# A change to a kernel

A Trainium2 kernel in raw Bass. Each change is traced through the code before it is run; then its result is given, and at the end why.

## The inputs

From the reference program:

~~~python
D_MODEL = 1024
BATCH = 1
SEQ = 1024
DEPTH = 1
MEM_LEN = 256
HEAD_DIM = 64
EPS = 1e-6
N_LRU_HEADS = 6
D_LRU = N_LRU_HEADS * HEAD_DIM
CONV_WIDTH = 4
LRU_C = 8.0
N_SWA_HEADS = 6
N_SWA_KV = 2
SWA_GROUP = N_SWA_HEADS // N_SWA_KV
D_SWA = N_SWA_HEADS * HEAD_DIM
D_SWA_KV = N_SWA_KV * HEAD_DIM
WINDOW = 128
BLOCK = 128
N_MEM_HEADS = 4
D_MEM = N_MEM_HEADS * HEAD_DIM
D_MIX = D_LRU + D_SWA + D_MEM
D_IN = 2 * D_LRU + D_SWA + 2 * D_SWA_KV + D_MEM
N_EXPERTS = 32
TOP_K = 4
D_FF = D_MODEL
SWIGLU_ALPHA = 1.702
SWIGLU_LIMIT = 7.0
MOE_BLOCK = 128
kernel_name = "hymba_style_rglru_swa_sink_mem_moe"
_drawn_inputs = setup_inputs
def setup_inputs(seed: int = 0) -> dict:
    key = jax.random.key(seed)
    ks = jax.random.split(key, 32)
    f32 = jnp.float32
    L = DEPTH
    def nrm(k, shape, scale):
        return jax.random.normal(k, shape, f32) * scale
    def gain(k, shape):
        return 1.0 + 0.05 * jax.random.normal(k, shape, f32)
    u = jax.random.uniform(ks[8], (L, D_LRU), f32, 0.9, 0.999)
    a0 = u ** (1.0 / LRU_C)
    lam = jnp.log(a0) - jnp.log1p(-a0)
    return {
        "x": jax.random.normal(ks[0], (BATCH, SEQ, D_MODEL), f32),
        "mem": jax.random.normal(ks[1], (BATCH, MEM_LEN, D_MODEL), f32),
        "g_mix": gain(ks[2], (L, D_MODEL)),
        "w_in": nrm(ks[3], (L, D_MODEL, D_IN), D_MODEL ** -0.5),
        "conv_w": nrm(ks[4], (L, CONV_WIDTH, D_LRU), CONV_WIDTH ** -0.5),
        "conv_b": nrm(ks[5], (L, D_LRU), 0.02),
        "lru_wa": nrm(ks[6], (L, N_LRU_HEADS, HEAD_DIM, HEAD_DIM), HEAD_DIM ** -0.5),
        "lru_ba": nrm(ks[7], (L, D_LRU), 0.02),
        "lru_wx": nrm(ks[9], (L, N_LRU_HEADS, HEAD_DIM, HEAD_DIM), HEAD_DIM ** -0.5),
        "lru_bx": nrm(ks[10], (L, D_LRU), 0.02),
        "lru_lambda": lam,
        "q_norm_swa": gain(ks[11], (L, HEAD_DIM)),
        "k_norm_swa": gain(ks[12], (L, HEAD_DIM)),
        "swa_sinks": nrm(ks[13], (L, N_SWA_HEADS), 0.5),
        "g_mem": gain(ks[14], (L, D_MODEL)),
        "w_mem_kv": nrm(ks[15], (L, D_MODEL, 2 * D_MEM), D_MODEL ** -0.5),
        "q_norm_mem": gain(ks[16], (L, HEAD_DIM)),
        "k_norm_mem": gain(ks[17], (L, HEAD_DIM)),
        "g_out_lru": gain(ks[18], (L, D_LRU)),
        "g_out_swa": gain(ks[19], (L, D_SWA)),
        "g_out_mem": gain(ks[20], (L, D_MEM)),
        "w_out": nrm(ks[21], (L, D_MIX, D_MODEL), D_MIX ** -0.5),
        "g_ffn": gain(ks[22], (L, D_MODEL)),
        "w_router": nrm(ks[23], (L, D_MODEL, N_EXPERTS), D_MODEL ** -0.5),
        "b_router": nrm(ks[24], (L, N_EXPERTS), 0.01),
        "w1": nrm(ks[25], (L, N_EXPERTS, D_MODEL, 2 * D_FF), D_MODEL ** -0.5),
        "b1": nrm(ks[26], (L, N_EXPERTS, 2 * D_FF), 0.02),
        "w2": nrm(ks[27], (L, N_EXPERTS, D_FF, D_MODEL), D_FF ** -0.5),
        "b2": nrm(ks[28], (L, N_EXPERTS, D_MODEL), 0.02),
    }
def setup_inputs(seed=0):
    import zlib
    import numpy as np
    out = dict(_drawn_inputs(seed))
    spreads = {}
    factors = {'lru_ba': 6.807, 'lru_bx': 3.945, 'swa_sinks': 6.046, 'b1': 6.773, 'b2': 7.801}
    for name, (base, spread) in spreads.items():
        noise = np.random.default_rng([zlib.crc32(name.encode()), seed]).standard_normal(out[name].shape)
        drawn = base * np.exp(spread * noise) if base else spread * noise
        out[name] = __import__('jax').numpy.asarray(drawn.astype(out[name].dtype))
    for name, factor in factors.items():
        out[name] = (out[name] * factor).astype(out[name].dtype)
    return out
~~~

## The kernel

This version passes the check below. Parts that the changes do not touch are left out, as marked.

~~~python
from contextlib import ExitStack
import concourse.bass as bass
from concourse import mybir
F32 = mybir.dt.float32
F32R = mybir.dt.float32r
F16 = mybir.dt.float16
BF16 = mybir.dt.bfloat16
I32 = mybir.dt.int32
U32 = mybir.dt.uint32
ALU = mybir.AluOpType
ACT = mybir.ActivationFunctionType
AX_X = mybir.AxisListType.X
P = 128
D = 1024
S = 1024
NT = S // P
KD = D // P
MEM = 256
DH = 64
NQ = 6
NM = 4
DL = 384
LT = DL // P
E = 32
TOPK = 4
FF = 1024
HALF = 512
EPS = 1e-6
LIMIT = 7.0
ALPHA = 1.702
PASS = 2 * P
MAXPART = S // PASS
NPASS = 50
XW = D + E
SLOT = 2048
NSLOT = 12
NPART = 2 * NSLOT
RAW = 6
SPLIT = 8
LEAD = 6
WHOLE = (8, 10)
AHEAD_OOB = 1 << 20
LRU, GATE, Q, K, V, QM = 0, 3, 6, 9, 10, 11
NCT = 13
C_GMIX, C_GMEM, C_CONVW, C_CONVB, C_BA, C_BX, C_LAM, C_QS, C_KS, C_QM, C_KM, C_GOL, C_GOS, C_GOM = (
    0, 8, 16, 28, 31, 34, 37, 40, 41, 42, 43, 44, 47, 50)
NCOL = 52
C_EPS, C_SP8, C_NSP8 = 52, 53, 56
NVEC = 10 + 8
NPOOLC = 11
NRT = 3
def hymba_layer(nc, x, mem, g_mix, w_in, conv_w, conv_b, lru_wa, lru_ba, lru_wx, lru_bx, lru_lambda,
# ... lines 53 to 55 left out
    with ExitStack() as ctx:
        def sb(name, shape, dt=F32):
            return ctx.enter_context(nc.sbuf_tensor(name, shape, dt))
        def sem(name):
            return ctx.enter_context(nc.semaphore(name))
# ... lines 61 to 63 left out
        ident = sb("ident", [P, P])
        st = sb("st", [P, 128])
        maskb = sb("maskb", [P, NT, E], BF16)
        top8 = sb("top8", [P, NT, 8])
        idx8 = sb("idx8", [P, NT, 8], U32)
        idxf = sb("idxf", [P, NT, 8])
        iota_e = sb("iota_e", [P, E])
# ... lines 71 to 78 left out
        TE, TPART, TTWO, TDBL, TALL = 0, P, 2 * P, 3 * P, 4 * P
# ... lines 80 to 88 left out
        def sb_early(name, shape, dt=F32):
            return early.enter_context(nc.sbuf_tensor(name, shape, dt))
# ... lines 91 to 96 left out
        sqtmp = ring[:, 9216:11264].rearrange("p (i t) -> p i t", i=2)
# ... lines 98 to 115 left out
        NH = 14
# ... lines 117 to 119 left out
        gate_w = sb_early("gate_w", [P, 2, LT, P])
# ... lines 121 to 125 left out
        def col(i, n=1):
            return vecs[:, i:i + n]
# ... lines 128 to 134 left out
        xrT = [uT[:, 9 + i, :].rearrange("p (k t) -> p k t", k=KD) for i in range(2)]
        lg, ex, mask, tmpe = (sqtmp[:, 1, i * NT * E:(i + 1) * NT * E].rearrange("p (t e) -> p t e", t=NT)
                              for i in range(4))
        gates, posm = (a[:, :, :].rearrange("p a b -> p (a b)")[:, 0:NT * E].rearrange("p (t e) -> p t e", t=NT)
                       for a in (km, vm))
        gatesT, b2_sb = uT[:, 11, :], uT[:, 12, :]
        b1_raw = uT[:, 0:2, :].rearrange("p a b -> p (a b)")
        b1_cols = km[:, :, :].rearrange("p a b -> p (a b)").rearrange("p (i e) -> p i e", e=E)
        early.close()
        w_hi = [sb(f"w_hi{i}", [P, 2, HALF], F32R) for i in range(SPLIT)]
        w_lo = [sb(f"w_lo{i}", [P, 2, HALF], F32R) for i in range(SPLIT)]
        xg = sb("xg", [P, 2, XW])
        onehot = sb("onehot", [P, NT, PASS], F16)
        iota_s = sb("iota_s", [P, S + PASS], F16)
        actT_f = sb("actT_f", [P, 4, P])
        b1w = sb("b1w", [P, 2 * FF], F32R)
# ... lines 151 to 159 left out
        ps = ctx.enter_context(nc.psum_tensor("ps", [P, 8, HALF], F32))
        mem_in, w_mem_in, vec_in, rt_in, wout_in, kz_in, b2_in, gbc_in = map(
            sem, "mem_in w_mem_in vec_in rt_in wout_in kz_in b2_in gbc_in".split())
# ... lines 163 to 189 left out
        op_done, op_out, h_sq, h_ms, h_root, xr_ready = map(
            sem, "op_done op_out h_sq h_ms h_root xr_ready".split())
        xt_done, xt_out, lg_done, lg_out = map(sem, "xt_done xt_out lg_done lg_out".split())
        ex_in, ex_done, mask_ready, pos_done, gates_ready, gt_done, gt_out, init_mm, init_ready = map(
            sem, "ex_in ex_done mask_ready pos_done gates_ready gt_done gt_out init_mm init_ready".split())
# ... lines 195 to 206 left out
            [sem(f"{n}{g}") for g in range(2)] for n in
            ("scattered h_free gel_ready act_ready at_done "
             "ahi_ready alo_ready combined xgt_done xhi_ready xlo_ready").split())
        vec_ps, vec_ready, lam_in, lam_exp, gw_in, rroot_ready, spread, lru_gained, kz_zero, padded = map(
            sem, "vec_ps vec_ready lam_in lam_exp gw_in rroot_ready spread lru_gained kz_zero padded".split())
        zeroed, moe_step = sem("zeroed"), sem("moe_step")
        units = [(h, LRU + c) for h in range(2) for c in range(LT)]
        units += [(h, c) for c in (K, Q, Q + 1, Q + 2, QM, QM + 1, GATE, GATE + 1, GATE + 2, V) for h in range(2)]
        upos = {u: i for i, u in enumerate(units)}
        def unit_bank(i):
            return i % 4 if units[i][1] != V else 6 + units[i][0]
        normt = [(uT[:, K, :], S, C_KS), (km[:, :, :].rearrange("p a b -> p (a b)"), 2 * MEM, C_KM)]
        normt += [(uT[:, Q + i, :], S, C_QS) for i in range(3)] + [(uT[:, QM + i, :], S, C_QM) for i in range(2)]
        norm_units = [(0, 0), (1, 0)] + [(h, n) for h in range(2) for n, (_, w, _) in enumerate(normt) if n and h < w // HALF]
        items = [(kind, b) for b in range(NT) for kind in ("swa", "mem")]
        def heads(kind):
            return NQ if kind == "swa" else NM
        def score_banks(kind):
            return [(h, h + 1) for h in range(0, heads(kind), 2)]
# ... lines 226 to 233 left out
        def whole_of(groups):
            return WHOLE if len(groups) == 1 else ()
        def next_x_bank(groups):
            return 5 if len(groups) == 1 else 4
        def ids_bank(groups):
            return 7 if len(groups) == 1 else 6
        def y_bank(groups, g, b):
            return 6 - 4 * b + g if len(groups) == 2 else 1 + 3 * b
        def counted(h, whole):
            return 3 if h % 2 == 0 and h // 2 - 1 in whole else 1
        def part(h):
            return ring[:, (h // 2 % RAW) * SLOT + (h % 2) * (SLOT // 2):(h // 2 % RAW) * SLOT + (h % 2 + 1) * (SLOT // 2)].rearrange(
                "p (k c) -> p k c", k=2)
        def pairs_apart(a):
            return a.rearrange("p k (c two) -> p k two c", two=2)
        def halves_of(a):
            return a.rearrange("p k (two c) -> p k two c", two=2)
        def slot(s):
            return ring[:, (s % RAW) * SLOT:(s % RAW + 1) * SLOT].rearrange("p (k c) -> p k c", k=4)
# ... lines 253 to 259 left out
        def load_vectors(eng, which):
            for base, k, at, n, src in vector_rows[which::2]:
                eng.dma_start(vrow[base:base + k, at:at + n], src).then_inc(vec_in, 16)
        block = ctx.enter_context(nc.Block())
        @block.sync
        def _(sp):
# ... lines 266 to 271 left out
            def load_wA(i):
                sp.dma_start(wA[i], wv[:, :, i * DL:(i + 1) * DL]).then_inc(wA_in[i], 16)
# ... lines 274 to 293 left out
            def load_slot(e, s):
                if s < 8:
                    src = w1v[bass.ds(e, 1), :, 4 * (s % 2):4 * (s % 2) + 4, HALF * (s // 2):HALF * (s // 2) + HALF]
                else:
                    src = w2v[bass.ds(e, 1), :, 2 * (s - 8):2 * (s - 8) + 2, :]
                dst = slot(s) if s < 8 else slot(s).rearrange("p (k b) c -> p k (b c)", k=2)
                sp.dma_start(dst, src.rearrange("o p k c -> (o p) k c")).then_inc(slot_in[s % RAW], 16)
            sp.wait_ge(ylru, LT)
            sp.dma_start(gbc, g_ffn.to_broadcast([P, D])).then_inc(gbc_in, 16)
            sp.wait_ge(lru_ss, 1)
            sp.wait_ge(yt_out, ytc[-1])
            sp.wait_ge(o_ss, len(items))
            for s in range(4):
                load_slot(0, s)
            sp.wait_ge(op_done, 6 * NT)
            sp.wait_ge(padded, 2)
            sp.dma_start(b2_sb[0:E, :], b2[0]).then_inc(b2_in, 16)
            sp.wait_ge(b1_zero, 1)
            for half in range(2):
                sp.dma_start(b1_raw[half * E:(half + 1) * E, :], b1[0]).then_inc(b1_in, 16)
            sp.wait_ge(ttab_ready, 1)
            for s in range(4, RAW):
                load_slot(0, s)
# ... lines 317 to 328 left out
        def _(po):
            po.memset(ident[:, :], 0.0).then_inc(pool_step, 1)
            po.memset(ones[:, :], 1.0).then_inc(pool_step, 1)
            po.memset(headcol[:, :], 0.0).then_inc(pool_step, 1)
            po.memset(band[:, :, :], 0.0).then_inc(pool_step, 1)
            po.memset(onesb[:, :], 1.0).then_inc(pool_step, 1)
            po.memset(gate_w[:, :, :, :], 0.0).then_inc(pool_step, 1)
            po.wait_ge(pool_step, 6)
            po.affine_select(out=ident[:, :], in_=ident[:, :], compare_op=ALU.not_equal, fill=1.0, base=0,
                             pattern=[[-1, P]], channel_multiplier=1).then_inc(pool_const, 1)
            for half in range(2):
                po.wait_ge(pool_const, half + 1)
                po.memset(headcol[half * DH:(half + 1) * DH, NH + half:NH + half + 1], 1.0).then_inc(pool_const, 1)
            po.wait_ge(pool_const, 3)
            po.affine_select(out=band[:, :, P:2 * P], in_=band[:, :, P:2 * P], compare_op=ALU.is_ge, fill=-1e30,
# ... lines 344 to 355 left out
            for g, w in enumerate((lru_wa, lru_wx)):
                for half in range(2):
                    po.dma_start(gate_w[half * DH:(half + 1) * DH, g, :, half * DH:(half + 1) * DH],
                                 w[0, half::2].rearrange("h i j -> i h j")).then_inc(gw_in, 16)
            po.dma_start(b_rt[:, :], b_router.to_broadcast([P, E])).then_inc(rt_in, 16)
            po.dma_start(sinkb[:, :], swa_sinks.to_broadcast([P, NQ])).then_inc(rt_in, 16)
            po.dma_start(w_rt[:, :, :], w_router[0].rearrange("(k p) c -> p k c", p=P)).then_inc(rt_in, 16)
            po.wait_ge(scaled, 3)
# ... lines 364 to 374 left out
            for c in range(LT):
# ... lines 376 to 378 left out
                po.wait_ge(lru_sq, c + 1)
                po.tensor_scalar(u, u, col(C_GOL + c), None, ALU.mult).then_inc(lru_gained, 1)
            for i in range(NT):
                po.wait_ge(xr_ready, i + 1)
# ... lines 383 to 386 left out
            po.wait_ge(xt_done, 2 * NT)
            po.memset(gatesT, 0.0).then_inc(padded, 1)
            po.memset(b2_sb, 0.0).then_inc(padded, 1)
            po.memset(b1_raw, 0.0).then_inc(b1_zero, 1)
            po.memset(xg[:, :, :], 0.0).then_inc(zeroed, 1)
# ... lines 392 to 395 left out
            po.memset(limit[:, 1, :], LIMIT + 1.0).then_inc(zeroed, 1)
            po.wait_ge(gates_ready, 1)
            po.dma_start(xrows.rearrange("(t p) c -> p t c", p=P)[:, :, D:XW], gates[:, :, :]).then_inc(gates_out, 16)
            po.wait_ge(gates_out, 16)
            none_reg, last_row = po.alloc_register("none"), po.alloc_register("last_row")
            po.reg_mov(none_reg, 0)
            def by_index(idx, g):
                return bass.IndirectOffsetOnAxis(ap=idx[:, g:g + 1], axis=0)
            def gather_x():
                po.wait_ge(zeroed, 2)
                for g in range(2):
                    po.reg_add(last_row, none_reg, S - 1)
                    po.indirect_dma_start(out=xg[:, g, :], out_offset=None, in_=xrows[:, :],
                                          in_offset=by_index(idx_next, g),
                                          bounds_check=last_row, oob_is_err=False).then_inc(xg_in, 16)
# ... lines 411 to 446 left out
        def _(act_e):
            load_vectors(act_e, 1)
            def root_of_mean(n):
                a, b = ((0, 2), (2, 6), (6, 10))[n]
                act_e.wait_ge(ms_ready, n + 1)
                act_e.activation(st[:, 32 + a:32 + b], st[:, 16 + a:16 + b], ACT.Sqrt).then_inc(rt_ready, 1)
# ... lines 453 to 472 left out
            def take_unit(i):
                h, c = units[i]
                act_e.wait_ge(in_done, i + 1)
                if i == 0:
                    act_e.wait_ge(sq_sum, 10)
                act_e.activation(uT[:, c, h * HALF:(h + 1) * HALF], ps[:, unit_bank(i), :], ACT.Copy).then_inc(in_out, 1)
# ... lines 479 to 491 left out
            def norm_square(n):
                t, w, g = normt[n]
                if n == 1:
                    act_e.wait_ge(mkv_out, 4)
                else:
                    act_e.wait_ge(in_out, upos[(1, (K, None, Q, Q + 1, Q + 2, QM, QM + 1)[n])] + 1)
                if n >= 2:
                    act_e.wait_ge(nss, n - 1)
                act_e.activation(sqtmp[:, n % 2, 0:w], t, ACT.Square).then_inc(nsq, 1)
            for i in range(8):
                take_unit(i)
# ... lines 503 to 542 left out
            def take_probs(j):
                kind, b = items[j]
                for k in range(0, heads(kind) // 2, 2):
                    act_e.wait_ge(pt_done, ytc[j] + k + 1)
                    if j:
                        act_e.wait_ge(pv_done, j)
                    act_e.activation(probsT[:, 4 * k:4 * k + 4, :], ps[:, 4, :].rearrange("p (a b) -> p a b", a=4),
                                     ACT.Copy).then_inc(pt_act, 1)
            def take_o(j):
                kind, b = items[j]
                w = heads(kind) * DH
                act_e.wait_ge(o_ready, j + 1)
                if j:
                    act_e.wait_ge(o_ss, j)
                act_e.activation(o_sq[:, 0:w], o_sb[:, j % 2, 0:w], ACT.Square,
                                 accum_out=st[:, 96 + j:97 + j]).then_inc(o_ss, 1)
# ... lines 559 to 571 left out
            for i in range(NT):
                act_e.wait_ge(op_out, 6 * i + 6)
                if i:
                    act_e.wait_ge(h_sq, i)
                act_e.activation(sqtmp[:, 0, :], xh[:, i, :], ACT.Square, accum_out=st[:, i:i + 1]).then_inc(h_sq, 1)
                act_e.wait_ge(h_ms, i + 1)
                act_e.activation(st[:, 16 + i:17 + i], st[:, 8 + i:9 + i], ACT.Sqrt).then_inc(h_root, 1)
                for m in range(2):
                    act_e.wait_ge(xt_done, 2 * i + m + 1)
                    if i >= 2:
                        act_e.wait_ge(lg_done, i - 1)
                    act_e.activation(xrT[i % 2][:, 4 * m:4 * m + 4, :],
                                     ps[:, 6, :].rearrange("p (a b) -> p a b", a=4), ACT.Copy).then_inc(xt_out, 1)
            act_e.wait_ge(ex_in, 1)
            act_e.activation(ex[:, :, :], ex[:, :, :], ACT.Exp).then_inc(ex_done, 1)
            for i in range(2):
                act_e.wait_ge(gt_done, 4 * i + 4)
                act_e.wait_ge(padded, 2)
                act_e.activation(gatesT[0:E, i * HALF:(i + 1) * HALF], ps[0:E, i, :], ACT.Copy).then_inc(gt_out, 1)
            def take_xhi(n, g, bank):
                act_e.wait_ge(xgt_done[g], n)
                act_e.activation(xT_hi[g][:, :, :], ps[:, bank:bank + 2, :].rearrange("p m (a b) -> p (m a) b", a=4),
                                 ACT.Copy).then_inc(xhi_ready[g], 1)
            act_e.wait_ge(op_done, 6 * NT)
            act_e.wait_ge(w_used, SPLIT)
            act_e.preload_act_table(ACT.Gelu_apprx_sigmoid)
            for s in range(LEAD):
                act_e.wait_ge(slot_in[s // 2], 16)
                act_e.activation(halves_of(w_hi[s][:, :, :]), pairs_apart(part(s)), ACT.Copy).then_inc(hi_ready, 1)
            act_e.wait_ge(ttab_ready, 1)
            take_xhi(1, 0, 4)
# ... lines 603 to 607 left out
            act_e.activation(b1w[:, :].rearrange("p (j two c) -> p j two c", j=4, two=2),
                             b1_raw.rearrange("p (j c two) -> p j two c", j=4, two=2), ACT.Copy).then_inc(b1_hi, 1)
            act_e.wait_ge(init_out, 16 * NT)
            total = act_e.value_load(ttab[0:1, TALL:TALL + 1], min_val=1, max_val=NPASS)
            with act_e.Fori(0, total) as p:
# ... lines 613 to 617 left out
                def body(groups):
                    whole = whole_of(groups)
                    def split_hi(s):
                        if s in whole:
                            return
                        act_e.wait_ge(slot_in[s % RAW], p32 + 16 * (s // RAW + 1))
                        for h in (2 * s, 2 * s + 1):
                            act_e.wait_ge(w_used, p24 + (h + 1 - (SPLIT if s - SPLIT // 2 in whole else 0)))
                            hi, raw = w_hi[h % SPLIT][:, :, :], part(h)
                            if s % NSLOT < 8:
                                hi, raw = halves_of(hi), pairs_apart(raw)
                            act_e.activation(hi, raw, ACT.Copy).then_inc(hi_ready, counted(h, whole))
                    def gelu(j):
                        for g in groups:
                            act_e.wait_ge(h_free[g], pieces[g] + (j + 3))
                            if j >= 2:
                                act_e.wait_ge(act_ready[g], pieces[g] + (j - 1))
                            act_e.activation(gel[:, g, j % 2, :], hm[:, g, j % 2, 0:HALF // 2],
                                             ACT.Gelu_apprx_sigmoid).then_inc(gel_ready[g], 1)
                    def take_ahi(j):
                        if j and len(groups) == 2:
                            for f in range(2):
                                act_e.wait_ge(act_ready[f], pieces[f] + (j + 1))
                                act_e.activation(actT[:, 0, :, 2 * j + f, :],
                                                 act[:, f, j % 2, :].rearrange("p (g t) -> p g t", g=2),
                                                 ACT.Copy).then_inc(ahi_ready[f], 1)
                            return
                        for g in groups:
                            act_e.wait_ge(at_done[g], pieces[g] + (j + 1))
                            act_e.activation(actT_f[:, j:j + 2, :] if 8 + j in whole else actT_hi[g][:, 2 * j:2 * j + 2, :],
                                             ps[:, 7 - g, 0:256].rearrange("p (a b) -> p a b", a=2),
                                             ACT.Copy).then_inc(ahi_ready[g], 1)
                    def combine(b):
                        if b == 0:
                            act_e.wait_ge(idxcur_ready, p + 1)
                            act_e.wait_ge(gate_copied, p + 1)
                            act_e.wait_ge(y_half, p + 1)
                        else:
                            act_e.wait_ge(w_used, p24 + (SPLIT + NPART))
                        for g in groups:
                            act_e.activation(y[:, g, b * HALF:(b + 1) * HALF], ps[:, y_bank(groups, g, b), :], ACT.Copy,
                                             scale=gate_cur[:, g:g + 1]).then_inc(combined[g], 1)
# ... lines 660 to 683 left out
        def _(pe):
# ... lines 685 to 688 left out
            def bank_of_transposes():
                n = tb[0]
                tb[0] += 1
                if n >= 4:
                    pe.wait_ge(tr_out, n - 3)
                return 4 + n % 4
# ... lines 695 to 702 left out
            def x_transposes(h):
                pe.wait_ge(scaled, 2 + h)
                for k in range(KD):
                    b = bank_of_transposes()
                    for t in range(4):
                        m = pe.transpose(ps[:, b, t * P:(t + 1) * P], xs[:, t, k * P:(k + 1) * P], ident[:, :])
                    m.then_inc(tr_done, 1)
# ... lines 710 to 749 left out
            def gate_products(c):
                pe.wait_ge(conv_done, c + 1)
                pe.wait_ge(gw_in, 64)
                if c == 0:
                    pe.wait_ge(tr_out, 20)
                else:
                    pe.wait_ge(gate_act, 4 * c)
                for g in range(2):
                    for h in range(2):
                        pe.matmul(ps[:, 4 + 2 * g + h, :], gate_w[:, g, c, :], lru_s[:, 0, h * HALF:(h + 1) * HALF],
                                  start=True, stop=True).then_inc(gate_mm, 1)
            def norm_sum(n):
                t, w, g = normt[n]
                if n == 0:
                    pe.wait_ge(pool_const, NPOOLC)
                    pe.wait_ge(gate_act, 4 * LT)
                pe.wait_ge(nsq, n + 1)
                for h in range(w // HALF):
                    m = pe.matmul(ps[0:NH, 4 + h, :], headcol[:, NH - 2 * n:2 * NH - 2 * n],
                                  sqtmp[:, n % 2, h * HALF:(h + 1) * HALF],
                                  start=n == 0, stop=n == len(normt) - 1)
                m.then_inc(nss, 1)
            def norm_spread(u):
                h, n = norm_units[u]
                pe.wait_ge(rroot_ready, h + 1)
                if u >= 4:
                    pe.wait_ge(normed, u - 3)
                pe.matmul(ps[:, 4 + u % 4, :], headrow[:, 2 * n:2 * n + 2, :].rearrange("p a b -> p (a b)"),
                          rroot[:, h * HALF:(h + 1) * HALF], start=True, stop=True).then_inc(spread, 1)
# ... lines 779 to 845 left out
            def transpose_o(j):
                kind, b = items[j]
                pe.wait_ge(o_ready, j + 1)
                if j:
                    pe.wait_ge(yt_out, ytc[j])
                for t in range(heads(kind) // 2):
                    m = pe.transpose(ps[:, 7, t * P:(t + 1) * P], o_sb[:, j % 2, t * P:(t + 1) * P], ident[:, :])
                m.then_inc(yt_done, 1)
# ... lines 854 to 878 left out
            def project(i):
                kk = 0
                for g, tiles in enumerate(groups):
                    for half in range(2):
                        if i:
                            pe.wait_ge(op_out, 6 * (i - 1) + 2 * g + half + 1)
                        for n, c in enumerate(tiles):
                            m = pe.matmul(ps[:, 2 * g + half, :], uT[:, c, i * P:(i + 1) * P],
                                          w_out_sb[:, kk + n, half * HALF:(half + 1) * HALF],
                                          start=n == 0, stop=n == len(tiles) - 1)
                        m.then_inc(op_done, 1)
                    kk += len(tiles)
            def route(i):
# ... lines 892 to 900 left out
                if i:
                    pe.wait_ge(lg_out, i)
                for k in range(KD):
                    m = pe.matmul(ps[:, 7, 0:E], xrT[i % 2][:, k, :], w_rt[:, k, :], start=k == 0, stop=k == KD - 1)
# ... lines 905 to 910 left out
            def token_ids(n, bank):
                pe.wait_ge(onehot_ready, n)
                for g in range(2):
                    for i in range(NT):
                        m = pe.matmul(ps[:, bank, g:g + 1], onehot[:, i, g * P:(g + 1) * P], tokid[:, i:i + 1],
                                      start=i == 0, stop=i == NT - 1)
                m.then_inc(ids_done, 1)
            pe.wait_ge(mask_ready, 1)
            pe.wait_ge(op_out, 6 * NT)
            for i in range(NT):
                for j in range(i + 1):
                    m = pe.matmul(ps[:, 2, i * E:(i + 1) * E], onesb[:, :] if j < i else tri[:, :], maskb[:, j, :],
                                  start=j == 0, stop=j == i)
            for j in range(NT):
                m = pe.matmul(ps[:, 3, 0:E], onesb[:, :], maskb[:, j, :], start=j == 0, stop=j == NT - 1)
            m.then_inc(pos_done, 1)
            pe.wait_ge(ptab_ready, 1)
            for a in range(3):
                m = pe.transpose(ps[0:1, 4, a * P:(a + 1) * P], ptab[:, a:a + 1], ident[:, :])
            m.then_inc(ttab_ps, 1)
            pe.wait_ge(gates_ready, 1)
            for i in range(NT):
                pe.transpose(ps[0:E, i // 4, (i % 4) * P:(i % 4 + 1) * P], gates[:, i, :], ident[:, :]).then_inc(gt_done, 1)
            token_ids(1, 6)
            pe.wait_ge(gt_out, 2)
            pe.wait_ge(b2_in, 16)
            for i in range(NT):
                for half in range(2):
                    u = 2 * i + half
                    if u >= 2:
                        pe.wait_ge(init_ready, u - 1)
                    pe.matmul(ps[:, 2 + u % 2, :], gatesT[:, i * P:(i + 1) * P], b2_sb[:, half * HALF:(half + 1) * HALF],
                              start=True, stop=True).then_inc(init_mm, 1)
            pe.wait_ge(b1_plus, 1)
            for i in range(2 * KD):
                m = pe.transpose(ps[:, 1, i * E:(i + 1) * E],
                                 b1_raw[0:E, (i // 2) * 2 * P:(i // 2 + 1) * 2 * P].rearrange("p (c two) -> p two c", two=2)[:, i % 2, :],
                                 ident[0:E, 0:E])
            m.then_inc(b1_turned, 1)
            def transpose_x(g, bank):
                for k in range(KD):
                    m = pe.transpose(ps[:, bank + k // 4, k % 4 * P:(k % 4 + 1) * P], xg[:, g, k * P:(k + 1) * P],
                                     ident[:, :])
                m.then_inc(xgt_done[g], 1)
            def three(acc, hi, lo, whi, wlo, first, last, shared=False):
                pe.matmul(acc, hi, whi, start=first, stop=False, skip_group_check=shared)
                pe.matmul(acc, hi, wlo, start=False, stop=False, skip_group_check=shared)
                return pe.matmul(acc, lo, whi, start=False, stop=last, skip_group_check=shared)
            pe.wait_ge(idx_ready, 1)
            pe.wait_ge(xg_in, 32)
            transpose_x(0, 4)
            total = pe.value_load(ttab[0:1, TALL:TALL + 1], min_val=1, max_val=NPASS)
            with pe.Fori(0, total) as p:
                two = pe.value_load(ttab[0:1, bass.ds(p + TTWO, 1)], min_val=0, max_val=1)
                dbl = pe.value_load(ttab[0:1, bass.ds(p + TDBL, 1)], min_val=0, max_val=NPASS)
                uses = pe.snap(p * (NPART // RAW))
                p32 = pe.snap(p * 32)
                pieces = (pe.snap(p * 4), pe.snap(dbl * 4))
# ... lines 969 to 972 left out
                    def wait_words(h):
                        s = h // 2
                        if s in whole:
                            pe.wait_ge(slot_in[s % RAW], p32 + 16 * (s // RAW + 1))
                        else:
                            pe.wait_ge(raw_done[s % RAW], uses + (2 * (s // RAW) + h % 2 + 1))
# ... lines 979 to 1112 left out
        def _(dve):
            chain = [0]
            def link(ins):
                chain[0] += 1
                ins.then_inc(dve_step, 1)
                dve.wait_ge(dve_step, chain[0])
# ... lines 1119 to 1122 left out
            L = [lamt[:, i, :] for i in range(6)]
# ... lines 1124 to 1217 left out
            def softmax_in(j):
# ... lines 1219 to 1221 left out
                for k, hs in enumerate(score_banks(kind)):
# ... lines 1223 to 1238 left out
                    else:
                        dve.tensor_scalar(dst, src, scale, None, ALU.mult).then_inc(sc_out, 1)
                dve.wait_ge(sc_out, scb[j + 1])
                mx = nmx[j % 3][:, 0:nh]
# ... lines 1243 to 1248 left out
                else:
                    dve.tensor_scalar(mx, mx, -1.0, None, ALU.mult).then_inc(nmx_ready, 1)
            def softmax_out(j):
                kind, b = items[j]
# ... lines 1253 to 1263 left out
            def normalise(j):
                kind, b = items[j]
                nh = heads(kind)
                sums = row_sums[j % 3][:, 0:nh]
                dve.wait_ge(pv_done, j + 1)
                if j >= 2:
                    dve.wait_ge(o_ss, j - 1)
                    dve.wait_ge(yt_done, j - 1)
                dve.tensor_tensor(o_sb[:, j % 2, 0:nh * DH].rearrange("p (h d) -> p h d", h=nh),
                                  ps[:, 6, 0:nh * DH].rearrange("p (h d) -> p h d", h=nh),
                                  sums.rearrange("p (h a) -> p h a", a=1).to_broadcast([P, nh, DH]),
                                  ALU.mult).then_inc(o_ready, 1)
            def take_y(j):
                kind, b = items[j]
                dve.wait_ge(yt_done, j + 1)
                base, g = (Q, C_GOS) if kind == "swa" else (QM, C_GOM)
                for t in range(heads(kind) // 2):
                    dve.tensor_scalar(uT[:, base + t, b * P:(b + 1) * P], ps[:, 7, t * P:(t + 1) * P], col(g + t), None,
                                      ALU.mult).then_inc(yt_out, 1)
# ... lines 1283 to 1308 left out
            def residual(i):
                if i % 4 == 0:
                    dve.wait_ge(x_again[i // 4], 16)
                for g in range(3):
                    for half in range(2):
                        n = 6 * i + 2 * g + half
                        dve.wait_ge(op_done, n + 1)
                        if g:
                            dve.wait_ge(op_out, n - 1)
                        hh = xh[:, i, half * HALF:(half + 1) * HALF]
                        dve.scalar_tensor_tensor(out=hh, in0=ps[:, 2 * g + half, :], scalar=grp[:, 8 * g + i:8 * g + i + 1],
                                                 in1=hh, op0=ALU.mult, op1=ALU.add).then_inc(op_out, 1)
            def ffn_norm(i):
                dve.wait_ge(h_sq, i + 1)
                dve.tensor_scalar(st[:, 8 + i:9 + i], st[:, i:i + 1], 1.0 / D, EPS, ALU.mult, ALU.add).then_inc(h_ms, 1)
                dve.wait_ge(h_root, i + 1)
                link(dve.reciprocal(st[:, 24 + i:25 + i], st[:, 16 + i:17 + i]))
                if i >= 2:
                    dve.wait_ge(xt_done, 2 * (i - 2) + 2)
                    dve.wait_ge(xrow_out[i % 2], 16 * (i // 2))
                dve.scalar_tensor_tensor(out=xrow[i % 2], in0=xh[:, i, :], scalar=st[:, 24 + i:25 + i], in1=gbc,
                                         op0=ALU.mult, op1=ALU.mult).then_inc(xr_ready, 1)
            def take_logits(i):
                dve.wait_ge(lg_done, i + 1)
                dve.tensor_tensor(lg[:, i, :], ps[:, 7, 0:E], b_rt[:, :], ALU.add).then_inc(lg_out, 1)
            dve.wait_ge(gbc_in, 16)
            for i in range(NT + 1):
                if i < NT:
                    residual(i)
                    ffn_norm(i)
                if i >= 1:
                    take_logits(i - 1)
            dve.wait_ge(lg_out, NT)
            for i in range(NT):
                m = dve.max(top8[:, i, :], lg[:, i, :])
            link(m)
            for i in range(NT):
                m = dve.max_index(idx8[:, i, :], top8[:, i, :], lg[:, i, :])
            link(m)
            dve.tensor_tensor(ex[:, :, :], lg[:, :, :], top8[:, :, 0:1].to_broadcast([P, NT, E]),
                              ALU.subtract).then_inc(ex_in, 1)
            link(dve.tensor_copy(idxf[:, :, :], idx8[:, :, :]))
            ie = iota_e[:, :].rearrange("p (a e) -> p a e", a=1).to_broadcast([P, NT, E])
            link(dve.tensor_tensor(mask[:, :, :], ie, idxf[:, :, 0:1].to_broadcast([P, NT, E]), ALU.is_equal))
            for k in range(1, TOPK):
                link(dve.tensor_tensor(tmpe[:, :, :], ie, idxf[:, :, k:k + 1].to_broadcast([P, NT, E]), ALU.is_equal))
                link(dve.tensor_tensor(mask[:, :, :], mask[:, :, :], tmpe[:, :, :], ALU.add))
            dve.tensor_copy(maskb[:, :, :], mask[:, :, :]).then_inc(mask_ready, 1)
            dve.wait_ge(ex_done, 1)
            link(dve.tensor_tensor(gates[:, :, :], ex[:, :, :], mask[:, :, :], ALU.mult))
            link(dve.tensor_reduce(st[:, 0:NT], gates[:, :, :], AX_X, ALU.add))
            link(dve.reciprocal(st[:, 8:8 + NT], st[:, 0:NT]))
            dve.tensor_tensor(gates[:, :, :], gates[:, :, :],
                              st[:, 8:8 + NT].rearrange("p (t a) -> p t a", a=1).to_broadcast([P, NT, E]),
                              ALU.mult).then_inc(gates_ready, 1)
            dve.wait_ge(pos_done, 1)
            link(dve.scalar_tensor_tensor(out=posm[:, :, :], in0=ps[:, 2, 0:NT * E].rearrange("p (t e) -> p t e", t=NT),
# ... lines 1366 to 1382 left out
            link(dve.tensor_tensor(tmpe[:, 2, :], tmpe[:, 2, :], cnt[:, :], ALU.mult))
            link(dve.tensor_reduce(st[:, 19:20], tmpe[:, 2, :], AX_X, ALU.add))
            link(dve.scalar_tensor_tensor(out=st[:, 20:21], in0=ptab[:, 1:2], scalar=float(-PASS), in1=st[:, 19:20],
                                          op0=ALU.mult, op1=ALU.add))
            dve.tensor_scalar(ptab[:, 2:3], st[:, 20:21], float(P), None, ALU.is_gt).then_inc(ptab_ready, 1)
            link(dve.tensor_copy(ttab[0:1, TALL:TALL + 1], cum[0:1, E - 1:E]))
            dve.wait_ge(ttab_ps, 1)
            flags, upto = dblrow[:, 0:P], dblrow[:, P:2 * P]
            link(dve.tensor_copy(flags, ps[0:1, 4, 2 * P:3 * P]))
            link(dve.tensor_tensor_scan(upto, flags, flags, 0.0, ALU.add, ALU.max))
            link(dve.tensor_tensor(ttab[0:1, TDBL:TDBL + P], upto, flags, ALU.subtract))
            dve.tensor_copy(ttab[0:1, 0:3 * P], ps[0:1, 4, 0:3 * P]).then_inc(ttab_ready, 1)
            dve.wait_ge(ttab_ready, 1)
            dve.wait_ge(zeroed, 4)
            total = dve.value_load(ttab[0:1, TALL:TALL + 1], min_val=1, max_val=NPASS)
            def make_onehot(n):
                e = dve.value_load(ttab[0:1, bass.ds(n + TE, 1)], min_val=0, max_val=E - 1)
                part = dve.value_load(ttab[0:1, bass.ds(n + TPART, 1)], min_val=0, max_val=MAXPART)
                slots = iota_s[:, bass.ds(part * PASS, PASS)]
                for i in range(NT):
                    m = dve.tensor_scalar(onehot[:, i, :], slots, posm[:, i, bass.ds(e, 1)], None, ALU.is_equal)
                m.then_inc(onehot_ready, 1)
            def make_idx(n, bank):
                dve.wait_ge(ids_done, n)
                dve.tensor_scalar(pad[:, :], ps[:, bank, 0:2], 0.0, float(AHEAD_OOB), ALU.is_equal, ALU.mult).then_inc(moe_step, 1)
                dve.wait_ge(moe_step, n)
                dve.scalar_tensor_tensor(out=idx_next[:, :], in0=ps[:, bank, 0:2], scalar=-1.0, in1=pad[:, :],
                                         op0=ALU.add, op1=ALU.add).then_inc(idx_ready, 1)
            def minus_hi(lo, x, hi):
                return dve.tensor_tensor(lo, x, hi.bitcast(F32), ALU.subtract)
            def take_xlo(n, g, bank):
                dve.wait_ge(xhi_ready[g], n)
                minus_hi(xT_lo[g][:, :, :], ps[:, bank:bank + 2, :].rearrange("p m (a b) -> p (m a) b", a=4),
                         xT_hi[g][:, :, :]).then_inc(xlo_ready[g], 1)
# ... lines 1417 to 1425 left out
            odd = b1_raw[0:2 * E, :].rearrange("p (n two) -> p two n", two=2)[:, 1, :]
            dve.tensor_scalar(odd, odd, 1.0, None, ALU.add).then_inc(b1_plus, 1)
            for u in range(2 * NT):
                i, half = u // 2, u % 2
                dve.wait_ge(init_mm, u + 1)
                hh = xh[:, i, half * HALF:(half + 1) * HALF]
                dve.tensor_tensor(hh, ps[:, 2 + u % 2, :], hh, ALU.add).then_inc(init_ready, 1)
            take_xlo(1, 0, 4)
            dve.wait_ge(b1_hi, 1)
            b1_words = b1w[E:2 * E, :].rearrange("p (j two c) -> p j two c", j=4, two=2)
            minus_hi(b1_words, b1_raw[E:2 * E, :].rearrange("p (j c two) -> p j two c", j=4, two=2),
                     b1_words).then_inc(b1_lo, 1)
            dve.wait_ge(b1_lo, 1)
            dve.wait_ge(init_out, 16 * NT)
            with dve.Fori(0, total) as p:
# ... lines 1441 to 1447 left out
                def body(groups):
                    whole = whole_of(groups)
                    def split_lo(s):
                        if s in whole:
                            return
                        for h in (2 * s, 2 * s + 1):
                            dve.wait_ge(hi_ready, p24 + (h + 1))
                            lo, raw, hi = w_lo[h % SPLIT][:, :, :], part(h), w_hi[h % SPLIT][:, :, :]
                            if s % NSLOT < 8:
                                lo, raw, hi = halves_of(lo), pairs_apart(raw), halves_of(hi)
                            minus_hi(lo, raw, hi).then_inc(raw_done[s % RAW], 1)
                    def clamp(j):
                        if 2 * j + 1 in whole:
# ... lines 1461 to 1478 left out
                    def times_gelu(j):
                        for g in groups:
                            dve.wait_ge(gel_ready[g], pieces[g] + (j + 1))
                            dve.wait_ge(h_free[g], pieces[g] + (j + 3))
                            if j == 3 and len(groups) == 2:
                                dve.wait_ge(alo_ready[g], pieces[g] + 2)
                            elif j >= 2:
                                dve.wait_ge(at_done[g], pieces[g] + (j - 1))
                            dve.scalar_tensor_tensor(out=act[:, g, j % 2, :], scalar=1.0 - LIMIT, op0=ALU.max,
                                                     in0=hm[:, g, j % 2, HALF // 2:HALF],
                                                     in1=gel[:, g, j % 2, :], op1=ALU.mult).then_inc(act_ready[g], 1)
# ... lines 1490 to 1503 left out
                    def select_expert():
                        dve.tensor_tensor(sel[:, :], ident[:, bass.ds(e, 1)].to_broadcast([P, P]),
                                          ident[:, bass.ds(e + E, 1)].to_broadcast([P, P]), ALU.add).then_inc(sel_ready, 1)
                    def take_gates():
                        dve.wait_ge(combined[0], p * 2 + 2)
                        dve.wait_ge(combined[1], dbl * 2 + 2)
                        dve.wait_ge(xg_in, p * 32 + 32)
                        dve.tensor_copy(gate_cur[:, :].rearrange("p (g a) -> p g a", a=1),
                                        xg[:, :, bass.ds(e + D, 1)]).then_inc(gate_copied, 1)
# ... lines 1513 to 1547 left out
_INS = ["x", "mem", "g_mix", "w_in", "conv_w", "conv_b", "lru_wa", "lru_ba", "lru_wx", "lru_bx", "lru_lambda",
        "q_norm_swa", "k_norm_swa", "swa_sinks", "g_mem", "w_mem_kv", "q_norm_mem", "k_norm_mem",
        "g_out_lru", "g_out_swa", "g_out_mem", "w_out", "g_ffn", "w_router", "b_router", "w1", "b1", "w2", "b2"]
def kernel(**inputs):
# ... lines 1552 to 1556 left out
    for name in _INS:
        a = _np.ascontiguousarray(inputs[name])
        arrays[f"in_{name}"] = a
        args.append(nc.dram_tensor(f"in_{name}", a.shape, mybir.dt.from_np(a.dtype), kind="ExternalInput").ap())
    xrows = nc.dram_tensor("token_rows", (S, XW), F32, kind="Internal").ap()
    out = nc.dram_tensor("out", (1, S, D), F32, kind="ExternalOutput").ap()
# ... lines 1563 to 1566 left out
~~~

## The check

Each version is built for the chip and then run in the instruction-level simulator with its race detector on. The run must end, and the outputs must be finite and agree with the reference within bounds. A version can fail by a data race, a semaphore race, a deadlock, NaN or inf, wrong values, a read of memory that it has not written, or a refusal by the build. The simulator fills memory that was never written with NaN and refuses most reads of bytes that still belong to an earlier tile.

## Change 1, to the kernel above

~~~diff
--- before.py
+++ after.py
@@ -138,9 +138,16 @@
         gates, posm = (a[:, :, :].rearrange("p a b -> p (a b)")[:, 0:NT * E].rearrange("p (t e) -> p t e", t=NT)
                        for a in (km, vm))
         gatesT, b2_sb = uT[:, 11, :], uT[:, 12, :]
+        gates3 = gate_w[:, :, :, :].rearrange("p a b c -> p (a b c)").rearrange("p (t k e) -> p t k e", t=NT, k=3)
+        gates3_r = gates3.bitcast(F32R)
+        b2_top = sqtmp[2 * E:3 * E, 0, :].bitcast(F32R)
         b1_raw = uT[:, 0:2, :].rearrange("p a b -> p (a b)")
         b1_cols = km[:, :, :].rearrange("p a b -> p (a b)").rearrange("p (i e) -> p i e", e=E)
         early.close()
+        with ExitStack() as between:
+            between.enter_context(nc.sbuf_tensor("below_words", [P, 14336 + 11 * S], F32))
+            words = between.enter_context(nc.sbuf_tensor("gate_words", [P, 2, S], F32R))
+        gatesT_r, b2_r = words[:, 0, :], words[:, 1, :]
         w_hi = [sb(f"w_hi{i}", [P, 2, HALF], F32R) for i in range(SPLIT)]
         w_lo = [sb(f"w_lo{i}", [P, 2, HALF], F32R) for i in range(SPLIT)]
         xg = sb("xg", [P, 2, XW])
@@ -210,6 +217,7 @@
         vec_ps, vec_ready, lam_in, lam_exp, gw_in, rroot_ready, spread, lru_gained, kz_zero, padded = map(
             sem, "vec_ps vec_ready lam_in lam_exp gw_in rroot_ready spread lru_gained kz_zero padded".split())
         zeroed, moe_step = sem("zeroed"), sem("moe_step")
+        b2_hi, b2_lo, g_hi, g_lo = map(sem, "b2_hi b2_lo g_hi g_lo".split())
         units = [(h, LRU + c) for h in range(2) for c in range(LT)]
         units += [(h, c) for c in (K, Q, Q + 1, Q + 2, QM, QM + 1, GATE, GATE + 1, GATE + 2, V) for h in range(2)]
         upos = {u: i for i, u in enumerate(units)}
@@ -307,7 +315,8 @@
                 load_slot(0, s)
             sp.wait_ge(op_done, 6 * NT)
             sp.wait_ge(padded, 2)
-            sp.dma_start(b2_sb[0:E, :], b2[0]).then_inc(b2_in, 16)
+            for k in range(3):
+                sp.dma_start(b2_sb[k * E:(k + 1) * E, :], b2[0]).then_inc(b2_in, 16)
             sp.wait_ge(b1_zero, 1)
             for half in range(2):
                 sp.dma_start(b1_raw[half * E:(half + 1) * E, :], b1[0]).then_inc(b1_in, 16)
@@ -582,12 +591,19 @@
                         act_e.wait_ge(lg_done, i - 1)
                     act_e.activation(xrT[i % 2][:, 4 * m:4 * m + 4, :],
                                      ps[:, 6, :].rearrange("p (a b) -> p a b", a=4), ACT.Copy).then_inc(xt_out, 1)
-            act_e.wait_ge(ex_in, 1)
+            act_e.wait_ge(b2_in, 48)
+            act_e.wait_ge(h_sq, NT)
+            act_e.activation(b2_top, b2_sb[2 * E:3 * E, :], ACT.Copy).then_inc(b2_hi, 1)
+            act_e.activation(b2_r[0:2 * E, :], b2_sb[0:2 * E, :], ACT.Copy).then_inc(b2_hi, 1)
+            act_e.wait_ge(ex_in, NT)
             act_e.activation(ex[:, :, :], ex[:, :, :], ACT.Exp).then_inc(ex_done, 1)
+            act_e.wait_ge(gates_ready, 1)
+            for k in (0, 2):
+                act_e.activation(gates3_r[:, :, k, :], gates[:, :, :], ACT.Copy).then_inc(g_hi, 1)
             for i in range(2):
                 act_e.wait_ge(gt_done, 4 * i + 4)
                 act_e.wait_ge(padded, 2)
-                act_e.activation(gatesT[0:E, i * HALF:(i + 1) * HALF], ps[0:E, i, :], ACT.Copy).then_inc(gt_out, 1)
+                act_e.activation(gatesT_r[0:3 * E, i * HALF:(i + 1) * HALF], ps[0:3 * E, i, :], ACT.Copy).then_inc(gt_out, 1)
             def take_xhi(n, g, bank):
                 act_e.wait_ge(xgt_done[g], n)
                 act_e.activation(xT_hi[g][:, :, :], ps[:, bank:bank + 2, :].rearrange("p m (a b) -> p (m a) b", a=4),
@@ -915,7 +931,7 @@
                         m = pe.matmul(ps[:, bank, g:g + 1], onehot[:, i, g * P:(g + 1) * P], tokid[:, i:i + 1],
                                       start=i == 0, stop=i == NT - 1)
                 m.then_inc(ids_done, 1)
-            pe.wait_ge(mask_ready, 1)
+            pe.wait_ge(mask_ready, NT)
             pe.wait_ge(op_out, 6 * NT)
             for i in range(NT):
                 for j in range(i + 1):
@@ -928,19 +944,22 @@
             for a in range(3):
                 m = pe.transpose(ps[0:1, 4, a * P:(a + 1) * P], ptab[:, a:a + 1], ident[:, :])
             m.then_inc(ttab_ps, 1)
-            pe.wait_ge(gates_ready, 1)
+            pe.wait_ge(g_lo, 1)
             for i in range(NT):
-                pe.transpose(ps[0:E, i // 4, (i % 4) * P:(i % 4 + 1) * P], gates[:, i, :], ident[:, :]).then_inc(gt_done, 1)
+                pe.transpose(ps[0:3 * E, i // 4, (i % 4) * P:(i % 4 + 1) * P],
+                             gates3[:, i, :, :].rearrange("p k e -> p (k e)"), ident[:, :]).then_inc(gt_done, 1)
             token_ids(1, 6)
-            pe.wait_ge(gt_out, 2)
-            pe.wait_ge(b2_in, 16)
-            for i in range(NT):
-                for half in range(2):
-                    u = 2 * i + half
+            def init_products(us):
+                for u in us:
+                    i, half = u // 2, u % 2
                     if u >= 2:
                         pe.wait_ge(init_ready, u - 1)
-                    pe.matmul(ps[:, 2 + u % 2, :], gatesT[:, i * P:(i + 1) * P], b2_sb[:, half * HALF:(half + 1) * HALF],
+                    pe.matmul(ps[:, 2 + u % 2, :], gatesT_r[:, i * P:(i + 1) * P], b2_r[:, half * HALF:(half + 1) * HALF],
                               start=True, stop=True).then_inc(init_mm, 1)
+            pe.wait_ge(gt_out, 2)
+            pe.wait_ge(b2_hi, 2)
+            pe.wait_ge(b2_lo, 1)
+            init_products(range(0, 10))
             pe.wait_ge(b1_plus, 1)
             for i in range(2 * KD):
                 m = pe.transpose(ps[:, 1, i * E:(i + 1) * E],
@@ -959,6 +978,7 @@
             pe.wait_ge(idx_ready, 1)
             pe.wait_ge(xg_in, 32)
             transpose_x(0, 4)
+            init_products(range(10, 2 * NT))
             total = pe.value_load(ttab[0:1, TALL:TALL + 1], min_val=1, max_val=NPASS)
             with pe.Fori(0, total) as p:
                 two = pe.value_load(ttab[0:1, bass.ds(p + TTWO, 1)], min_val=0, max_val=1)
@@ -1331,29 +1351,28 @@
             def take_logits(i):
                 dve.wait_ge(lg_done, i + 1)
                 dve.tensor_tensor(lg[:, i, :], ps[:, 7, 0:E], b_rt[:, :], ALU.add).then_inc(lg_out, 1)
+            def choose(i):
+                dve.wait_ge(lg_out, i + 1)
+                link(dve.max(top8[:, i, :], lg[:, i, :]))
+                dve.tensor_scalar(ex[:, i, :], lg[:, i, :], top8[:, i, 0:1], None, ALU.subtract).then_inc(ex_in, 1)
+                link(dve.max_index(idx8[:, i, :], top8[:, i, :], lg[:, i, :]))
+                link(dve.tensor_copy(idxf[:, i, :], idx8[:, i, :]))
+                link(dve.tensor_scalar(mask[:, i, :], iota_e[:, :], idxf[:, i, 0:1], None, ALU.is_equal))
+                for k in range(1, TOPK):
+                    link(dve.scalar_tensor_tensor(out=mask[:, i, :], in0=iota_e[:, :], scalar=idxf[:, i, k:k + 1],
+                                                  in1=mask[:, i, :], op0=ALU.is_equal, op1=ALU.add))
+                dve.tensor_copy(maskb[:, i, :], mask[:, i, :]).then_inc(mask_ready, 1)
             dve.wait_ge(gbc_in, 16)
             for i in range(NT + 1):
+                if i == NT:
+                    dve.wait_ge(b2_hi, 1)
+                    dve.tensor_tensor(b2_r[2 * E:3 * E, :], b2_sb[2 * E:3 * E, :], b2_top.bitcast(F32), ALU.subtract).then_inc(b2_lo, 1)
                 if i < NT:
                     residual(i)
                     ffn_norm(i)
                 if i >= 1:
                     take_logits(i - 1)
-            dve.wait_ge(lg_out, NT)
-            for i in range(NT):
-                m = dve.max(top8[:, i, :], lg[:, i, :])
-            link(m)
-            for i in range(NT):
-                m = dve.max_index(idx8[:, i, :], top8[:, i, :], lg[:, i, :])
-            link(m)
-            dve.tensor_tensor(ex[:, :, :], lg[:, :, :], top8[:, :, 0:1].to_broadcast([P, NT, E]),
-                              ALU.subtract).then_inc(ex_in, 1)
-            link(dve.tensor_copy(idxf[:, :, :], idx8[:, :, :]))
-            ie = iota_e[:, :].rearrange("p (a e) -> p a e", a=1).to_broadcast([P, NT, E])
-            link(dve.tensor_tensor(mask[:, :, :], ie, idxf[:, :, 0:1].to_broadcast([P, NT, E]), ALU.is_equal))
-            for k in range(1, TOPK):
-                link(dve.tensor_tensor(tmpe[:, :, :], ie, idxf[:, :, k:k + 1].to_broadcast([P, NT, E]), ALU.is_equal))
-                link(dve.tensor_tensor(mask[:, :, :], mask[:, :, :], tmpe[:, :, :], ALU.add))
-            dve.tensor_copy(maskb[:, :, :], mask[:, :, :]).then_inc(mask_ready, 1)
+                    choose(i - 1)
             dve.wait_ge(ex_done, 1)
             link(dve.tensor_tensor(gates[:, :, :], ex[:, :, :], mask[:, :, :], ALU.mult))
             link(dve.tensor_reduce(st[:, 0:NT], gates[:, :, :], AX_X, ALU.add))
@@ -1386,6 +1405,8 @@
                                           op0=ALU.mult, op1=ALU.add))
             dve.tensor_scalar(ptab[:, 2:3], st[:, 20:21], float(P), None, ALU.is_gt).then_inc(ptab_ready, 1)
             link(dve.tensor_copy(ttab[0:1, TALL:TALL + 1], cum[0:1, E - 1:E]))
+            dve.wait_ge(g_hi, 2)
+            dve.tensor_tensor(gates3_r[:, :, 1, :], gates[:, :, :], gates3[:, :, 0, :], ALU.subtract).then_inc(g_lo, 1)
             dve.wait_ge(ttab_ps, 1)
             flags, upto = dblrow[:, 0:P], dblrow[:, P:2 * P]
             link(dve.tensor_copy(flags, ps[0:1, 4, 2 * P:3 * P]))
@@ -1430,7 +1451,8 @@
                 dve.wait_ge(init_mm, u + 1)
                 hh = xh[:, i, half * HALF:(half + 1) * HALF]
                 dve.tensor_tensor(hh, ps[:, 2 + u % 2, :], hh, ALU.add).then_inc(init_ready, 1)
-            take_xlo(1, 0, 4)
+                if u == 11:
+                    take_xlo(1, 0, 4)
             dve.wait_ge(b1_hi, 1)
             b1_words = b1w[E:2 * E, :].rearrange("p (j two c) -> p j two c", j=4, two=2)
             minus_hi(b1_words, b1_raw[E:2 * E, :].rearrange("p (j c two) -> p j two c", j=4, two=2),
~~~

### Trace

1. Hunks in order.
 - `gates3`: view of `gate_w`, with an F32R bitcast. `b2_top`: `sqtmp[64:96, 0, :]`. `words`: a temporary F32R allocation after `early.close()`, giving `gatesT_r`, `b2_r`.
 - Semaphores `b2_hi b2_lo g_hi g_lo`.
 - SP: three b2 loads, `b2_in` reaching 48.
 - ACT: `b2_top`, `b2_r[0:64]`, `ex_in` to NT, two gate copies, 96-row gate evacuation.
 - PE: `mask_ready` to NT, `g_lo` for `gates_ready`, 96-row transposes, F32R products split 0..9 and 10..15 around `transpose_x`.
 - DVE: `choose(i)` per tile, the b2 remainder at `i == NT`, the gate remainder before `ttab_ps`, `take_xlo` at u = 11.

2. Do the shapes fit? `gate_w` holds 2·3·128 = 768 words per partition; `gates3` needs 8·3·32 = 768. It fits exactly.

3. Where is `words`? It skips 14336 + 11·1024 = 25600 words after the early base. The constants point to `uT` at word 14336, with rows 11 and 12 at 25600 and 26624, where `gatesT` and `b2_sb` sit. Support: `w_hi` takes 0..8191, `w_lo` 8192..16383, so `w_lo[6:8]` covers 14336..16383, just where `b1_raw = uT[:, 0:2]` would be, and `LEAD = 6` avoids those two. The declaration of `uT` is left out, so this is inference. On it, rows 96..127 of both operands hold the zeros of `po.memset(gatesT, 0.0)` and `po.memset(b2_sb, 0.0)`, so K = 128 reads written bytes.

4. Is b2 split in a safe order? Loads go to partitions 0:32, 32:64, 64:96 after `padded` 2 and `op_done` 48. ACT waits `b2_in` 48, all three DMAs complete, as the Trainium skill requires 16 for each. It reads 64:96 into `b2_top`, then rounds 0:64 in place. DVE waits `b2_hi` 1 before overwriting 64:96 with the remainder, so ACT's read of those rows is over. PE waits `b2_hi` 2 and `b2_lo` 1. Ordered.

5. Can `b2_top` hit a live buffer? `sqtmp[:, 0]` is ring words 9216..10239, in slot 4. Its last Square is covered by `act_e.wait_ge(h_sq, NT)`. SP loads slots 4 and 5 only after `ttab_ready`, which DVE raises later than its read of `b2_top`; the `tensor_copy` before it is behind linked operations, and `b2_lo` reaches PE only afterwards. But does `ttab_ready` itself prove that read complete? DVE is strict FIFO and the intervening `link` waits follow the read; the Trainium skill gives VectorE one in-order queue. Closed.

6. Does the new wait at `i == NT` deadlock? DVE waits `b2_hi`; ACT needs `b2_in` 48; SP needs `op_done` 48 and `padded` 2; Pool needs `xt_done` 16. The tile-7 transposes need `xr_ready` 8, which `ffn_norm(7)` has raised in the preceding trip. ACT passed its loop with `lg_done` 6 for i = 7. No edge returns to DVE. Part of `route` is left out.

7. `choose(0)`, run at i = 1: wait `lg_out` 1, linked max, subtract with a per-partition F32 scalar, linked `max_index`, linked conversion, four linked mask steps, `maskb`, `mask_ready` 1. Every same-engine read after write here has a `link` or, for `lg`, the wait on `lg_out`; the Trainium skill reports stale reads of a VectorE scalar operand with no semaphore between. Tile 4 and tile 7 touch other slices; final counts are `ex_in` 8 and `mask_ready` 8, as waited. Old `tmpe` uses vanish; the later `tmpe[:, 2, :]` has its first write in left-out lines. `iota_e` is now read earlier; its writer is left out. PE's `pool_const` NPOOLC wait in `norm_sum` precedes all projection, which would order it if it is one of those constants.

8. Could `choose` disturb `ex` on ACT? Exp waits for all eight subtractions, and `gates = ex * mask` waits `ex_done`. Closed.

9. Gate split. ACT writes k = 0 and 2 after `gates_ready`; DVE waits `g_hi` 2, writes k = 1, raises `g_lo`; PE transposes after that. The old user of these bytes, `gate_products`, finished through `gate_mm` long before. Output rows are k·32+e: hi·b2hi, lo·b2hi, hi·b2lo. The sum drops only lo·lo, so values should hold. Transpose input and output are both F32; 96 columns give 96 PSUM partitions.

10. What else owns `gate_w` after `early.close()`? ACT writes `w_hi` only after waiting `gt_done` 8, and the `w_lo` work depends on `hi_ready`. Pool's memsets of `xg` and `limit` do come before the gate copies. `xg` at 16384..18495 falls within the inferred `uT`, away from `gate_w`. The position of `limit` is left out, so an overlap is neither shown nor excluded.

11. Split products. PE u = 0..9, b1 transposes to bank 1, `transpose_x(0, 4)` to banks 4 and 5, then u = 10..15 in banks 2 and 3. u = 10 waits `init_ready` 9, which DVE reaches without `take_xlo`. u = 13 waits 12, raised at DVE's u = 11 before `take_xlo` in program order. `take_xlo` waits ACT's `xhi_ready`; `take_xhi` itself waits only for `xgt_done`, already issued before u = 10. No cycle. `idx_ready` and `b1_plus` precede DVE's loop; `make_idx` is called in left-out lines.

12. PSUM in that stretch: ACT then DVE read banks 4 and 5 in the order of `xhi_ready`; PE writes 2 and 3, DVE reads each after `init_mm`, and the two-deep `init_ready` wait frees it. The gates' bank 1 was evacuated by `gt_out` 2 before b1 goes there. No shared bank × quadrant.

13. New overlap in time: ACT writes `xT_hi[0]` and DVE `xT_lo[0]` while PE may still read `gatesT_r` and `b2_r` at 25600..27647. Before the change all products were issued before `transpose_x`. The printed late tensors end at 8192 + 8192 + 2112 + 1024 + 640 + 512 + 2048 = 22720, so the next ones may reach that area; where `xT_hi` lies is left out. This is the open point: an overlap there would be a race.

14. F32R operands: ACT and DVE write F32R views, and zero is exact in either type. Partition starts 0 and 64 with at most 96 or 32 rows are regular. In DVE's b2 subtraction both SBUF inputs start at partition 64, the same quadrant. No illegal operand shows.

15. Weighing. Counts, banks and in-place splits all close. The riskiest new access is PE's late read of `words` beside `take_xhi`/`take_xlo`; no printed line places `xT_hi`, so it is a possible race, not a shown one. The riskiest printed one, DVE's in-place overwrite of b2 rows 64:96, is closed by `dve.wait_ge(b2_hi, 1)`. The forecast is a pass, with a data race as the main alternative.

Verdict before the run: it passes the check (chance of passing: 69 in 100).

### Result

The version read memory that it had not written, or went out of bounds.

~~~text
RuntimeError: Attempt to read data for sbuf tensor gate_words (id: 46) accessed memory that's potentially conflicting with
  - uT (line 90, 
~~~

## Trying a fix

The message says that a read through `gate_words` met bytes still held by `uT`; the rest of it is cut. The only reads through `words` are the operands `gatesT_r[:, ...]` and `b2_r[:, ...]` in `init_products`, which change 1 put in place of the `uT` views. They take 128 partitions. Writes through `words` cover fewer: ACT fills `gatesT_r[0:3 * E]` and `b2_r[0:2 * E]`, DVE fills `b2_r[2 * E:3 * E]`, so partitions 0 to 95. Partitions 96 to 127 hold only the zeros that Pool wrote through `gatesT` and `b2_sb`, views of `uT`. Step 3 counted those as written bytes, but they belong to the earlier tensor. The products must read only rows written through `words`. Limiting both operands to `3 * E` does that without a new F32R memset or wait. `gates3_r` and `b2_top` stay within their own tensors.

~~~diff
--- before.py
+++ after.py
@@ -955,5 +955,6 @@
                     if u >= 2:
                         pe.wait_ge(init_ready, u - 1)
-                    pe.matmul(ps[:, 2 + u % 2, :], gatesT_r[:, i * P:(i + 1) * P], b2_r[:, half * HALF:(half + 1) * HALF],
+                    pe.matmul(ps[:, 2 + u % 2, :], gatesT_r[0:3 * E, i * P:(i + 1) * P],
+                              b2_r[0:3 * E, half * HALF:(half + 1) * HALF],
                               start=True, stop=True).then_inc(init_mm, 1)
             pe.wait_ge(gt_out, 2)
~~~

Every row of both operands is now written through `words` before `gt_out` 2, `b2_hi` 2 and `b2_lo` 1 let the products start. The dropped rows added only zeros, so the sums stay the same, and no count or space changes. The new risk is a 96-row F32R product. The larger risk is a fault hidden so far: products 10 to 15 run beside `take_xhi` and `take_xlo`, and the place of `xT_hi` is left out. A pass is likelier. Chance of passing: 83 in 100.

The patched version passed the check.

The run confirms that the 96-row products pass the check with the split around `transpose_x` kept; a chip was not used. The patch cures the fault: the refused rows are no longer read. It gives up nothing of the change. That they "added only zeros" rests on where `uT` lies, a left-out line that the try did not flag. No printed line now reads what `po.memset(gatesT, 0.0)` clears, so the zeros it writes look spare; its increment is still needed, since SP and ACT wait for `padded` 2.

## Why change 1 failed

The deciding rule is the check's: most reads, these matmul operands included, are refused while their bytes still belong to an earlier tensor. Ownership goes by the name that wrote the bytes last, so a clear made under the old name does not serve a read under the new one.

The old product read `gatesT` and `b2_sb`, the names that Pool had cleared, and that protected it. If the rows coincide as the constants indicate, likely only the checker objects to the wider read: the memsets were ordered before PE through `padded` and `gt_out`. A chip run: not run.

The trace in hindsight. Step 3 went wrong. It concluded "so K = 128 reads written bytes", assuming that a write under one tensor's name counts for another's. The unrestricted operands, set against the writes' `0:3 * E` and the check's sentence on an earlier tile's bytes, showed the gap. Step 14 considered these operands again but asked only about type, partition starts and row counts, and took the counts of the writes for those of the read.

Step 10 also says that Pool's memsets of `xg` and `limit` "do come before the gate copies". No printed wait orders ACT's copies after `zeroed`: the wait just before them is on `gates_ready`, and the earlier wait on `b2_in` reaches back only to `padded`. That claim was unsupported.

Step 13's open overlap with `xT_hi` concerns the split around `transpose_x`. The patched version keeps that split, and its run reported no race. Step 15 therefore named the wrong riskiest access.

To carry over. When a change reads old bytes through a newly allocated overlapping tensor, list the partitions each write covers under the new name and compare them with the full range of every read. A clear made under the old name does not count for this checker.
